# A change to a kernel

A Trainium2 kernel in Tile. Each change is traced through the code before it is run; then its result is given, and at the end why.

## The inputs

From the reference program:

~~~python
D_MODEL = 1024
BATCH = 1
SEQ = 256
DEPTH = 4
N_MIXERS = 3
NORM_EPS = 1e-6
HG_HEADS = 8
HG_DK = D_MODEL // HG_HEADS
HG_DV = D_MODEL // HG_HEADS
HG_HK = HG_HEADS * HG_DK
HG_HV = HG_HEADS * HG_DV
HG_CHUNK = 16
FOX_HEADS = 16
FOX_DH = D_MODEL // FOX_HEADS
FOX_BLOCK = 128
SSM_DI = 2 * D_MODEL
SSM_HEADDIM = 64
SSM_HEADS = SSM_DI // SSM_HEADDIM
SSM_GROUPS = 8
SSM_STATE = 128
SSM_CONV = 4
SSM_CHUNK = 64
SSM_CONV_DIM = SSM_DI + 2 * SSM_GROUPS * SSM_STATE
SSM_IN = 2 * SSM_DI + 2 * SSM_GROUPS * SSM_STATE + SSM_HEADS
PEER_HEADS = 8
PEER_NKEYS = 128
PEER_EXPERTS = PEER_NKEYS * PEER_NKEYS
PEER_DKEY = 256
PEER_HALF = PEER_DKEY // 2
PEER_TOPK = 16
PEER_TOKEN_BLOCK = 128
N_HGRN = (DEPTH + 2) // 3
N_FOX = (DEPTH + 1) // 3
N_SSM = DEPTH // 3
kernel_name = 'hgrn2_fox_ssd_peer_interleaved_trunk'
_drawn_inputs = setup_inputs
def setup_inputs(seed: int = 0) -> dict:
    key = jax.random.key(seed)
    k = jax.random.split(key, 24)
    f32 = jnp.float32
    def nrm(i, shape, scale):
        return jax.random.normal(k[i], shape, f32) * scale
    dsc = D_MODEL ** -0.5
    dt0 = jnp.exp(jax.random.uniform(k[15], (N_SSM, SSM_HEADS), f32, math.log(1e-3), math.log(1e-1)))
    return {
        'x': nrm(0, (BATCH, SEQ, D_MODEL), 1.0),
        'norm_mix': 1.0 + nrm(1, (DEPTH, D_MODEL), 0.02),
        'norm_ffn': 1.0 + nrm(2, (DEPTH, D_MODEL), 0.02),
        'norm_final': 1.0 + nrm(3, (D_MODEL,), 0.02),
        'hgrn_lb_logits': nrm(4, (DEPTH, HG_HK), 0.5),
        'hgrn_w_in': nrm(5, (N_HGRN, D_MODEL, 2 * HG_HK + 2 * HG_HV), dsc),
        'hgrn_gnorm': 1.0 + nrm(6, (N_HGRN, HG_DV), 0.02),
        'hgrn_w_out': nrm(7, (N_HGRN, HG_HV, D_MODEL), HG_HV ** -0.5),
        'fox_w_in': nrm(8, (N_FOX, D_MODEL, 3 * D_MODEL + FOX_HEADS), dsc),
        'fox_b_f': jax.random.uniform(k[9], (N_FOX, FOX_HEADS), f32, 1.0, 6.0),
        'fox_w_out': nrm(10, (N_FOX, D_MODEL, D_MODEL), dsc),
        'ssm_w_in': nrm(11, (N_SSM, D_MODEL, SSM_IN), dsc),
        'ssm_conv_w': nrm(12, (N_SSM, SSM_CONV, SSM_CONV_DIM), SSM_CONV ** -0.5),
        'ssm_conv_b': nrm(13, (N_SSM, SSM_CONV_DIM), 0.02),
        'ssm_dt_bias': dt0 + jnp.log(-jnp.expm1(-dt0)),
        'ssm_a_log': jnp.log(jax.random.uniform(k[14], (N_SSM, SSM_HEADS), f32, 1.0, 16.0)),
        'ssm_d': 1.0 + nrm(16, (N_SSM, SSM_HEADS), 0.1),
        'ssm_gnorm': 1.0 + nrm(17, (N_SSM, SSM_DI), 0.02),
        'ssm_w_out': nrm(18, (N_SSM, SSM_DI, D_MODEL), SSM_DI ** -0.5),
        'peer_w_q': nrm(19, (DEPTH, D_MODEL, PEER_HEADS * PEER_DKEY), dsc),
        'peer_keys': nrm(20, (DEPTH, PEER_HEADS, 2, PEER_NKEYS, PEER_HALF), PEER_HALF ** -0.5),
        'peer_u': nrm(21, (DEPTH, PEER_EXPERTS, D_MODEL), dsc),
        'peer_v': nrm(22, (DEPTH, PEER_EXPERTS, D_MODEL), 0.05),
    }
def setup_inputs(seed=0):
    import zlib
    import numpy as np
    out = dict(_drawn_inputs(seed))
    spreads = {}
    factors = {'norm_ffn': 7.294, 'norm_final': 3.001, 'hgrn_gnorm': 2.963, 'ssm_gnorm': 3.658}
    for name, (base, spread) in spreads.items():
        noise = np.random.default_rng([zlib.crc32(name.encode()), seed]).standard_normal(out[name].shape)
        drawn = base * np.exp(spread * noise) if base else spread * noise
        out[name] = __import__('jax').numpy.asarray(drawn.astype(out[name].dtype))
    for name, factor in factors.items():
        out[name] = (out[name] * factor).astype(out[name].dtype)
    return out
~~~

## The kernel

This version passes the check below. Parts that the changes do not touch are left out, as marked.

~~~python
from contextlib import ExitStack
from itertools import chain
import numpy as np
import concourse.bass as bass
import concourse.tile as tile
from concourse import mybir
from concourse._compat import with_exitstack
F32 = mybir.dt.float32
BF16 = mybir.dt.bfloat16
I32 = mybir.dt.int32
U32 = mybir.dt.uint32
U8 = mybir.dt.uint8
AF = mybir.ActivationFunctionType
OP = mybir.AluOpType
AX = mybir.AxisListType
P = 128
T = 256
D = 1024
DC = D // P
DEPTH = 4
EPS = 1e-6
UNIT = 2048
HALF = UNIT // 2
TOPK = 16
NQ = TOPK // 2
NGB = 7
# ... lines 27 to 37 stand in the diff
SPAN = 56
MOST = ((3.6, 2), (3.5, 2), (2.8, 2), (3.4, 2), (99, 0), (99, 0), (2.8, 2), (2.8, 2))
CONST = {}
def _constants():
    p = np.arange(P)[:, None]
    f = np.arange(P)[None, :]
    chunk_f = f // 32
    tri = (p <= f)
    tri256 = (p <= np.arange(256)[None, :])
    mid = chunk_f * 32 + 15
    rb = []
    rb.append(tri.astype(np.float32))
    rb.append(tri.astype(np.float32) - (p <= mid))
    cols = np.concatenate([np.arange(0, 32), np.arange(64, 96)])[None, :]
    rb.append(((p > cols) & (p < (cols // 32 + 1) * 32)).astype(np.float32))
    cols = np.arange(0, 64)[None, :]
    rb.append(((p > cols) & (p < 64)).astype(np.float32))
    cols = np.concatenate([np.arange(32, 64), np.arange(96, 128)])[None, :]
    rb.append(((p <= cols) & (p >= (cols // 32) * 32)).astype(np.float32))
# ... lines 57 to 66 stand in the diff
    off, arrs = 0, []
    for name, a in parts:
        a = np.ascontiguousarray(a.astype(np.float32))
# ... lines 70 to 76 stand in the diff
    a = w.reshape(c // 4, 4, P, n // 512, 512).transpose(3, 0, 2, 1, 4)
    return np.ascontiguousarray(a).reshape((n // 512) * (c // 4), P, UNIT)
def _out_units(w):
    k, n = w.shape
    c = k // P
    a = w.reshape(c // 4, 4, P, n // 512, 512).transpose(0, 3, 2, 1, 4)
    return np.ascontiguousarray(a).reshape((n // 512) * (c // 4), P, UNIT)
def _cols(v):
    return np.ascontiguousarray(v.reshape(-1, P).T)
def _rows(v):
    r = np.zeros((P, 32), np.float32)
    r[:, :v.shape[0]] = v[None]
    return r
PARAMS = {}
UNITS = {}
def _layout(x, norm_mix, norm_ffn, norm_final, hgrn_lb_logits, hgrn_w_in, hgrn_gnorm, hgrn_w_out,
            fox_w_in, fox_b_f, fox_w_out, ssm_w_in, ssm_conv_w, ssm_conv_b, ssm_dt_bias, ssm_a_log,
            ssm_d, ssm_gnorm, ssm_w_out, peer_w_q, peer_keys, peer_u, peer_v):
    a = {}
    a["x"] = np.ascontiguousarray(x.reshape(2, P, D))
    a["last"] = np.ascontiguousarray(norm_final[None])
    def cols(w, *cuts):
        return np.concatenate([w[:, c * 512:(c + 1) * 512] for c in cuts], axis=1)
    for j in range(2):
        a[f"hg{j}"] = np.concatenate([_in_units(cols(hgrn_w_in[j], 2, 3, 0, 1, 4, 5, 6, 7)), _out_units(hgrn_w_out[j])])
    w = fox_w_in[0]
    a["fox"] = np.concatenate([_in_units(cols(w, 4, 5, 0, 2, 1, 3)), _out_units(fox_w_out[0])])
    w2 = ssm_w_in[0]
    a["ssm"] = np.concatenate([_in_units(cols(w2, 8, 10, 4, 5, 9, 11, 6, 7, 0, 1, 2, 3)), _out_units(ssm_w_out[0])])
    for i in range(DEPTH):
        a["wq%d" % i] = _in_units(peer_w_q[i])
    def small(m):
        m = np.concatenate([m, np.zeros((m.shape[0], 32 - m.shape[1]), m.dtype)], axis=1)
# ... lines 110 to 122 stand in the diff
    off = 0
    for name, arr in parts:
# ... lines 125 to 131 stand in the diff
@with_exitstack
def trunk(ctx: ExitStack, tc: tile.TileContext, d: dict, out: bass.AP):
    nc = tc.nc
    SB = bass.MemoryType.PSUM
    cpool = ctx.enter_context(tc.tile_pool(name="c", bufs=1))
    rawp = ctx.enter_context(tc.tile_pool(name="raw", bufs=NRAW))
    wk2 = ctx.enter_context(tc.tile_pool(name="wk2", bufs=2))
    psp = ctx.enter_context(tc.tile_pool(name="ps", bufs=4, space=SB))
    pjp = ctx.enter_context(tc.tile_pool(name="pj", bufs=2, space=SB))
    accp = ctx.enter_context(tc.tile_pool(name="acc", bufs=2, space=SB))
    ctx.enter_context(tc.manual_schedule())
    ncst = sum(n for _, n in CONST.values())
    npar = sum(n for _, n in PARAMS.values())
# ... lines 145 to 151 stand in the diff
    for name, n in sizes:
        at_[name] = arena[:, o_:o_ + n]
        o_ += n
    HB = [at_["h0"], at_["h1"]]
# ... lines 156 to 164 stand in the diff
            def f(o, *a, **k):
                dve[0] += 0.17 + 0.00102 * max([o.free_size()] + [i.free_size() for i in a if hasattr(i, "free_size")])
                return getattr(nc.vector, name)(o, *a, **k)
            return f
    vec = Vector()
    tm = vec.tensor_tensor
    stt = vec.scalar_tensor_tensor
    ghosts = (AF.Copy, AF.Identity, AF.Square, AF.Tanh)
    table = [None]
    def act(o, i, f, **k):
        if f not in ghosts:
            table[0] = f
        nc.scalar.activation(o, i, f, **k)
    def C(name):
        o, n = CONST[name]
        return cst[:, o:o + n]
    def PR(name):
# ... lines 182 to 192 stand in the diff
        pe[0] += max(0.27, 0.0017 * m.free_size())
        nc.tensor.matmul(o, w, m, start=start, stop=stop)
# ... lines 195 to 198 left out
    def hidden(s):
        return HB[(s - 1) % 2 if s else 0][:, 0:D]
    def spare_of(s):
        return HB[s % 2 if s else 1]
    def middle(kind):
        at = [len(EARLY[kind]) * UNIT]
        most = MIX - len(LATE[kind]) * UNIT
        def al(n):
            o = at[0]
            at[0] += n
            assert at[0] <= most, (kind, at[0], most)
            return mix[:, o:o + n]
        return al
    def outer(kind, t):
        at = [0 if t else MIX - len(LATE[kind]) * UNIT]
        most = len(EARLY[kind]) * UNIT if t else MIX
        def al(n):
            o = at[0]
            at[0] += n
            assert at[0] <= most, (kind, at[0], most)
            return mix[:, o:o + n]
# ... lines 220 to 226 stand in the diff
        else:
            return None
        return mix[:, o:o + UNIT]
# ... lines 230 to 233 left out
    for l in range(DEPTH):
        nm = ("hg%d" % (l // 3), "fox", "ssm", "hg%d" % (l // 3))[l]
        n = UNITS[KIND[l] if KIND[l] != "ssd" else "ssm"]
        for t in range(2):
# ... lines 238 to 244 stand in the diff
    asked = {("early", 0), ("soon", 0), ("late", 0), ("next", 0)}
    for u in range(28, len(stream)):
        t, l, i, where = places[u]
        if where is not None and not t:
            k = KIND[l]
            token = ("early" if i in EARLY[k] else "soon" if i in SOON[k] else "next" if i in NEXT[k] else "late"), l
            if token not in asked:
                asked.add(token)
                order.append(token)
        order.append(u)
    over = set()
    order.reverse()
    raws = {}
    pos = [0, 0]
    def loads():
        while order:
            u = order[-1]
            if u == "rest":
                nc.sync.dma_start(cst, d["const"])
                nc.sync.dma_start(par, d["par"])
            elif u == "keys":
                nc.sync.dma_start(keys, d["keys"][0].rearrange("p (g k) -> p g k", g=16))
# ... lines 267 to 279 left out
                    r = rawp.tile([P, UNIT], F32, name="raw")
# ... lines 281 to 305 left out
    def out_project(nm, yT, acc):
        n = len(yT)
        for g in range(n // 4):
            for e in range(2):
                if g == 0:
                    acc.append(pjp.tile([P, 512], F32, name="pj"))
# ... lines 312 to 315 left out
    later = deferred.append
# ... lines 317 to 327 left out
    class Plan:
# ... lines 329 to 343 left out
        def run(self, most, ahead):
            units = sorted(self.units, key=lambda u: u[0])
            units.reverse()
            for n in range(max(self.slots) + 1):
# ... lines 348 to 350 left out
                def due(m):
# ... lines 352 to 368 left out
    def turned(src, use, n=4):
        b = bank().rearrange("p (c t) -> p c t", c=4)
        for c in range(n):
            turn(b[:, c], src[:, c * P:(c + 1) * P])
        later(lambda: use(b))
    def normed(h, t, acc, row, xn, alone=False):
# ... lines 375 to 379 left out
        def add(e):
            if not alone:
                tm(h[:, es[e]], acc[e], h[:, es[e]], op=OP.add)
            elif e:
                vec.tensor_copy(h[:, es[e]], acc[e])
            else:
                nc.scalar.copy(h[:, es[e]], acc[e])
# ... lines 387 to 394 left out
        def scale():
            vec.reciprocal(r, r)
            for e in range(2):
# ... lines 398 to 405 left out
                else:
                    vec.tensor_scalar(xn[:, es[e]], h[:, es[e]], r, None, op0=OP.mult)
        def weighed(q, b):
            c = slice(4 * q, 4 * q + 4)
            tm(xT[:, c], b, weights[:, 8 * row + 4 * q:8 * row + 4 * q + 4].unsqueeze(2).to_broadcast([P, 4, P]), op=OP.mult)
        both = [lambda e=e: square(e) for e in range(2)]
        if last and t:
            both.insert(0, lambda: act(spare, eps, AF.Sqrt))
            for e in range(2):
                both.insert(2 + 2 * e, lambda e=e: tm(row[:, es[e]], src[e], row[:, es[e]], op=OP.mult))
            both.insert(3, lambda: vec.tensor_scalar(st[:, 3:4], st[:, 0:1], 1.0 / D, EPS, op0=OP.mult, op1=OP.add))
        elif acc is not None:
            adds = [lambda e=e: add(e) for e in range(2)]
            if alone:
                yield from slot(lambda: deferred.extend(adds))
# ... lines 421 to 424 left out
        yield from slot(lambda: deferred.extend(both))
        for f in (root, scale):
            yield from slot(lambda: later(f))
        if not last:
            yield from slot(*(lambda q=q: turned(xn[:, es[q]], lambda b: weighed(q, b)) for q in range(2)))
# ... lines 430 to 436 stand in the diff
        S = S.rearrange("p (h v) -> p h v", h=8)
        LB, OMLB = SG, LF
# ... lines 439 to 441 left out
        AT = al(D).rearrange("p (h t) -> p h t", h=8)
        V, KD = al(D), al(D)
        QE = KD.rearrange("p (h v) -> p h v", h=8)
        Y = [LF[:, q * 512:(q + 1) * 512] for q in range(2)]
        yT = K.rearrange("p (c t) -> p c t", c=8)
        ms = wk2.tile([P, 2, 4], F32, name="ms")
        rb = C("rb")
# ... lines 449 to 460 stand in the diff
            vec.tensor_reduce(w[:, :, 5:6], w[:, :, 0:4], axis=AX.X, op=OP.add)
            vec.tensor_reduce(w[:, :, 6:7], w[:, :, 1:l + 1], axis=AX.X, op=OP.add)
            vec.reciprocal(w[:, :, 5:6], w[:, :, 5:6])
            tm(w[:, :, 7:8], w[:, :, 6:7], w[:, :, 5:6], op=OP.mult)
            for q in range(2):
                b = bank()
                for k in range(4):
                    mm(b[:, k * P:(k + 1) * P], w[:, q * 4 + k, 7:8].to_broadcast([P, P]), ident, True, True)
                nc.scalar.copy(LB[:, sl[q]], b)
                act(OMLB[:, sl[q]], b, AF.Identity, scale=-1.0, bias=1.0)
        def blank():
            nc.gpsimd.memset(AT.rearrange("p h t -> p (h t)"), 0.0)
        def forget(g):
            act(K[:, sl[g]], ub.pop("f%d" % g), AF.Sigmoid)
        def bounded(g):
            if j:
                tm(K[:, sl[g]], K[:, sl[g]], OMLB[:, sl[g]], op=OP.mult)
                tm(K[:, sl[g]], K[:, sl[g]], LB[:, sl[g]], op=OP.add)
        def logs():
            act(LF, K, AF.Ln)
        def inputs():
            vec.tensor_scalar(K, K, -1.0, 1.0, op0=OP.mult, op1=OP.add)
# ... lines 483 to 500 left out
        def keys_turn(q):
            def factors(bk):
                tm(KM, bk, EI, op=OP.mult)
                for i, c in ((0, 0), (1, 2)):
                    tm(KX[:, :, i * 32:i * 32 + 32], bk[:, :, c * 32:c * 32 + 32],
                       E4[:, :, 256 + i * 32:256 + i * 32 + 32], op=OP.mult)
                tm(KX[:, :, 64:128], bk[:, :, 0:64], E4[:, :, 320:384], op=OP.mult)
            turned(K[:, sl[q]], factors)
        def queries_factors(q):
            qt = QT[:, q * 4:q * 4 + 4]
            tm(QM, qt, E4[:, :, P:2 * P], op=OP.mult)
            for i, c in ((0, 0), (1, 2)):
                tm(QX[:, :, i * 32:i * 32 + 32], qt[:, :, c * 32 + 32:c * 32 + 64],
                   E4[:, :, 384 + i * 32:384 + i * 32 + 32], op=OP.mult)
            tm(QX[:, :, 64:128], qt[:, :, 64:128], E4[:, :, 448:512], op=OP.mult)
            if t == 1:
                tm(QE[:, q * 4:q * 4 + 4], qt, E4[:, :, 0:P], op=OP.mult)
        def intra(q):
            ba = bank().rearrange("p (h n) -> p h n", h=4)
            for k in range(4):
                mm(ba[:, k], KM[:, k], QM[:, k], True, True)
                for i, c in ((0, 0), (1, 2)):
# ... lines 523 to 529 stand in the diff
                hs = slice((q * 4 + k) * P, (q * 4 + k + 1) * P)
                mm(b[:, k * P:(k + 1) * P], KD[:, hs], V[:, hs], True, True)
            later(lambda: nc.scalar.copy(S[:, q * 4:q * 4 + 4], b.rearrange("p (h v) -> p h v", h=4)))
        def heads_out(q):
            b = ob[q] = bank()
            for k in range(4):
                hh = q * 4 + k
                hs = slice(hh * P, (hh + 1) * P)
                o = b[:, k * P:(k + 1) * P]
                mm(o, AT[:, hh], V[:, hs], True, t == 0)
                if t:
                    mm(o, QE[:, hh], S[:, hh], False, True)
            later(lambda: act(TM, b, AF.Square))
        def heads_mean(q):
            vec.tensor_reduce(ms[:, q], TM.rearrange("p (h n) -> p h n", h=4), axis=AX.X, op=OP.add)
            act(ms[:, q], ms[:, q], AF.Sqrt, scale=1.0 / P, bias=eps)
        def heads_scale(q):
            vec.reciprocal(ms[:, q], ms[:, q])
            tm(Y[q].rearrange("p (h n) -> p h n", h=4), ob.pop(q).rearrange("p (h n) -> p h n", h=4),
               ms[:, q].unsqueeze(2).to_broadcast([P, 4, P]), op=OP.mult)
        def gates(g):
            sg, b = SG[:, sl[g]], ub.pop("g%d" % g)
            act(sg, b, AF.Tanh, scale=0.5)
            gate_in[g] = b
        def gated(g):
# ... lines 555 to 564 stand in the diff
            p.at(14, free, ("soon", l))
        p.halves(range(16), project(nm, ub, ["f0", "f1", "q0", "q1", "v0", "v1", "g0", "g1"]))
        p.at(0, bounds)
# ... lines 568 to 611 left out
    def log1p_exp(z, w):
# ... lines 613 to 615 left out
        vec.tensor_scalar(w[1], w[0], 2.0, None, op0=OP.add)
        vec.reciprocal(w[1], w[1])
        tm(w[0], w[0], w[1], op=OP.mult)
        tm(w[1], w[0], w[0], op=OP.mult)
        yield
        vec.tensor_scalar(w[2], w[1], 1.0 / 17, None, op0=OP.mult)
        for k in range(7, 0, -1):
            if k == 3:
                yield
            stt(w[2], w[2], 1.0 / (2 * k + 1), w[1], op0=OP.add, op1=OP.mult)
        yield
        stt(w[2], w[2], 1.0, w[0], op0=OP.add, op1=OP.mult)
    def small_proj(w_, bias, use, mem):
        z, *w = (mem[:, i * 32:i * 32 + 32] for i in range(4))
        wv = w_.rearrange("p (c n) -> p c n", c=DC)
        def first():
            b = bank()
            for c in range(DC):
                mm(b[:, 0:32], xT[:, c], wv[:, c], c == 0, c == DC - 1)
            later(lambda: tm(z, b[:, 0:32], PR(bias), op=OP.add))
        def steps():
            yield from log1p_exp(z, w)
            use(z, w[2])
            yield
        return first, steps()
# ... lines 641 to 646 stand in the diff
        al = outer("fox", t)
        if t:
            V.append(al(D))
            KT.append(al(D))
        KT = [k.rearrange("p (b t) -> p b t", b=8) for k in KT]
        QT = al(8 * P).rearrange("p (b t) -> p b t", b=8)
        SC = [al(512).rearrange("p (i s) -> p i s", i=2) for _ in range(4)]
# ... lines 654 to 656 left out
        nk = 1 + t
        ub, sts, acc = {}, {}, []
        def forget(z, w):
            lf = LF[:, t]
            vec.tensor_scalar(lf, z, 0.0, -1.0, op0=OP.min, op1=OP.mult)
            stt(lf, w, 2.0, lf, op0=OP.mult, op1=OP.add)
        gate = small_proj(wf, "bf", forget, gmem)
        def values(g):
            nc.scalar.copy(V[t][:, g * 512:(g + 1) * 512], ub.pop("v%d" % g))
        def queries(g):
            act(TM[0], ub.pop("q%d" % g), AF.Copy, scale=0.125)
        def queries_turn(g):
            turned(TM[0], lambda b: nc.scalar.copy(QT[:, 4 * g:4 * g + 4], b))
        def keys_(g):
            nc.scalar.copy(TM[1], ub.pop("k%d" % g))
        def keys_turn(g):
            turned(TM[1], lambda b: nc.scalar.copy(KT[t][:, 4 * g:4 * g + 4], b))
        def scores(j):
            bs = [bank() for _ in range(2)]
            for i, b in enumerate(bs):
                hh = 2 * j + i
                if t == 0:
                    mm(b[:, 0:P], LF[:, 0, hh:hh + 1].to_broadcast([P, P]), tri, True, False)
                else:
                    mm(b[:, 0:T], LF[:, 0, hh:hh + 1].to_broadcast([P, P]), tri256, True, False)
                    mm(b[:, P:T], LF[:, 1, hh:hh + 1].to_broadcast([P, P]), tri, False, False)
            for i, b in enumerate(bs):
                ps = slice(i * 64, i * 64 + 64)
                for s in range(nk):
                    mm(b[:, s * P:(s + 1) * P], QT[ps, j], KT[s][ps, j], False, s == nk - 1)
            later(lambda: shares(j, bs))
        def shares(j, bs):
# ... lines 689 to 695 stand in the diff
        def scaled(j):
            st, sc = sts.pop(j), SC[j % 4][:, :, 0:nk * P]
            vec.reciprocal(st[:, 2:4], st[:, 2:4])
            for i in range(2):
                vec.tensor_scalar(sc[:, i], sc[:, i], st[:, 2 + i:3 + i], None, op0=OP.mult)
        def scores_turn(j):
            sc = SC[j % 4]
            b = bank().rearrange("p (i s t) -> p i s t", i=2, s=2)
            for i in range(2):
                for s in range(nk):
                    turn(b[:, i, s], sc[:, i, s * P:(s + 1) * P])
            later(lambda: nc.scalar.copy(PT[j % 2][:, :, 0:nk], b[:, :, 0:nk]))
        def out_heads(j):
            b = bank()
            for s in range(nk):
                for i in range(2):
                    hs = slice((2 * j + i) * 64, (2 * j + i + 1) * 64)
                    mm(b[i * 64:i * 64 + 64, 0:P], V[s][:, hs], PT[j % 2][:, i, s], s == 0, s == nk - 1)
            later(lambda: nc.scalar.copy(YT[:, j], b[:, 0:P]))
        p = Plan()
        p.halves(range(12), project("fox", ub, ["v0", "v1", "q0", "k0", "q1", "k1"]))
# ... lines 717 to 725 left out
        for j in range(8):
# ... lines 727 to 729 left out
            p.pe(n + 2, scores_turn, j, us=0.3 * nk)
            p.pe(n + 3, out_heads, j, us=0.53 * nk)
        gen = out_project("fox", [YT[:, i] for i in range(8)], acc)
        p.halves([16, 17, 21], gen, False)
        p.halves([22], gen)
        yield from p.run(*MOST[2 * l + t])
        carry["acc"] = acc
    def ssd(l, t, carry):
        al = middle("ssd")
# ... lines 739 to 747 stand in the diff
        UT = al(512)
        BT = al(8 * P).rearrange("p (b t) -> p b t", b=8)
# ... lines 750 to 754 left out
        LM = [al(T).rearrange("p (i s) -> p i s", i=2) for _ in range(3)]
        SM = [al(T).rearrange("p (i s) -> p i s", i=2) for _ in range(2)]
        CB = al(T).rearrange("p (g s) -> p g s", g=2)
        XT = al(16 * P).rearrange("p (b t) -> p b t", b=16)
        BK = YB[:, 0:T].rearrange("p (g s) -> p g s", g=2)
        Z = [m[:, 0:4].rearrange("p b t -> p (b t)") for m in (BT, CT)] + [u[:, 0:512] for u in UF]
        cw, cb = cwb[:, 0:128].rearrange("p (b w) -> p b w", w=4), cwb[:, 128:160]
        sd, sg = PR("sd"), PR("sg")
        ub, gate_in, sums, acc = {}, {}, {}, []
# ... lines 764 to 772 stand in the diff
            stt(DT, w, 2.0, DT, op0=OP.mult, op1=OP.add)
            stt(DA, DT, -1.0, ea, op0=OP.mult, op1=OP.mult)
        gate = small_proj(wdt, "dtb", steps, RR)
        def suffix():
            b = bank()
            mm(b[:, 0:32], tri if t else after, DA, True, True)
            later(lambda: act(suf, b[:, 0:32], AF.Exp))
# ... lines 780 to 786 left out
        def evac(k):
            nc.scalar.copy(UT, ub.pop(k))
        def evac_turn(k):
            u, c = U[k % 2], slice(col(k), col(k) + 4)
            later(lambda: vec.tensor_copy(u[:, :, 0:3], HALO[:, c]))
            turned(UT, lambda b: nc.scalar.copy(u[:, :, 3:131], b))
# ... lines 793 to 799 left out
        def taps(k, half):
# ... lines 801 to 905 left out
        heads = [13 + q for q in range(8)] + [15 + q for q in range(8, 16)]
        for j in range(4):
# ... lines 908 to 912 left out
            else:
                n = heads[4 * j + 3] + 1
# ... lines 915 to 917 left out
        for q, n in enumerate(heads):
# ... lines 919 to 931 left out
        gen2 = out_project("ssm", [XT[:, i] for i in range(16)], acc)
        for n in range(62, 78):
# ... lines 934 to 940 stand in the diff
        QB = spare_of(s)[:, 0:512]
# ... lines 942 to 956 stand in the diff
            b = pjp.tile([P, 512], F32, name="pj")
            ws = [raws[pos[1] // 4 + i][0].rearrange("p (k n) -> p k n", k=4) for i in range(2)]
            for hh in range(2):
                e, c = slice(hh * 256, hh * 256 + 256), slice(2 * hh, 2 * hh + 2)
                for k in range(DC):
                    mm(b[:, e], xT[:, k], ws[k // 4][:, k % 4, e], k == 0, k == DC - 1)
                yield from slot(lambda: later(lambda: nc.scalar.copy(QB[:, e], b[:, e])))
                yield from slot(lambda: turned(QB[:, e], lambda b: nc.scalar.copy(QT[:, c], b[:, 0:2]), n=2))
                sb = bank()
                for i in range(2):
                    mm(sb[:, i * P:(i + 1) * P], QT[:, 2 * hh + i], keys[:, 2 * hh + i], True, True)
                yield from slot(lambda: later(lambda: nc.scalar.copy(SS[:, hh], sb[:, 0:256].rearrange("p (c k) -> p c k", c=2))))
                scored.add((s, hh))
            for _ in range(8):
                quarter("wq%d" % l, lambda w: None)
        if not s:
            yield from alone()
# ... lines 974 to 976 left out
        for i, g in enumerate(gs):
            p.at(2 * i + 1, evac, g)
            p.pe(2 * i + 2, turns, g)
# ... lines 980 to 986 stand in the diff
            r = slice(8 * k, 8 * k + 8)
            for dv, di, src in chains:
                vec.max(dv[:, r], src)
            yield
            for dv, di, src in chains:
                vec.max_index(di[:, r], dv[:, r], src)
            yield
            if k == 0:
# ... lines 995 to 1005 stand in the diff
        af = wk2.tile([P, 2, TOPK], F32, name="af", bufs=1)
        cs = wk2.tile([P, TOPK * TOPK], F32, name="cs", bufs=1)
        eq = cs.bitcast(BF16).rearrange("p (c k j) -> p c k j", c=2, k=TOPK)
        cs = cs.rearrange("p (a b) -> p a b", a=TOPK)
        ix = wk2.tile([P, 2, NQ], I32, name="ix", bufs=4)
        gs = wk2.tile([P, 2, 2, NQ], F32, name="gs", bufs=4)
        gt = wk2.tile([P, 4], F32, name="gt")
        ig = wk2.tile([P, 2, TOPK], F32, name="ig")
# ... lines 1014 to 1016 left out
        def sums(n):
            o = cs[:, 0:n, 0:n] if n == TOPK else cs.rearrange("p a b -> p (a b)")[:, 0:n * n].rearrange("p (a b) -> p a b", a=n)
            tm(o, sv[:, 0, 0:n].unsqueeze(2).to_broadcast([P, n, n]), sv[:, 1, 0:n][:, None, :].to_broadcast([P, n, n]),
               op=OP.add)
# ... lines 1021 to 1037 left out
        if (s, hh) == (0, 0):
# ... lines 1039 to 1052 left out
            got[s, hh] = ix, gs, 4
# ... lines 1054 to 1060 left out
            vec.tensor_copy(sf[:, :, b], si[:, :, b])
            many = sums(TOPK)
# ... lines 1063 to 1066 left out
            act(ig[:, 1], ts, AF.Exp, bias=m, accum_out=z)
            parts(b, 4)
            yield from chosen(b, TOPK)
            for o, g, i, j in places:
                vec.tensor_copy(ix[o, g, 4:8], igv[i, 0, 4:8, j])
            vec.reciprocal(r, z)
            vec.tensor_scalar(ig[:, 1], ig[:, 1], r, None, op0=OP.mult)
# ... lines 1074 to 1081 stand in the diff
            parts(slice(0, TOPK), 4)
            vec.tensor_scalar(m, ts[:, 0:1], -1.0, None, op0=OP.mult)
            act(ig[:, 1], ts, AF.Exp, bias=m, accum_out=z)
            yield
            yield from chosen(slice(0, TOPK), TOPK)
            vec.reciprocal(r, z)
            vec.tensor_scalar(ig[:, 1], ig[:, 1], r, None, op0=OP.mult)
            yield
            for o, g, i, j in places:
                vec.tensor_copy(gs[o, g], igv[i, :, :, j])
# ... lines 1092 to 1107 stand in the diff
        for g in range(2):
            for e in range(2):
                b = bank()
                for c in range(4):
                    for j in range(2):
                        mm(b[j * 64:j * 64 + 64, c * P:(c + 1) * P], xT[:, 4 * e + c, g * 64:g * 64 + 64], ident, True, True)
                todo.append((XR[:, g, e * 512:(e + 1) * 512], b))
        return todo
    pairs = [(s, hh, q) for s, hh in heads for q in range(NQ)]
# ... lines 1117 to 1119 left out
    LAST = 2 * NQ * 8 * (STAGES - 1)
    END = [GB[(LAST + k) % NGB] for k in range(NGB)] + [mix[:, o:o + 2 * D] for o in range(3 * D, MIX - 2 * D + 1, 2 * D)]
    def buffer(n):
        return GB[n % NGB] if n < LAST else END[(n - LAST) % len(END)]
    def fetch(n):
        (s, hh, q), g = pairs[n // 2], n % 2
        nc.gpsimd.indirect_dma_start(buffer(n), None, d["uv"],
                                     bass.IndirectOffsetOnAxis(ap=got[s, hh][0][:, g, q:q + 1], axis=0))
    def known(i):
        s, hh, _ = pairs[i]
        return got[s, hh][2] if (s, hh) in got else 0
    def fetches(n):
        while sent[0] < 2 * len(pairs) and pairs[sent[0] // 2][2] < known(sent[0] // 2):
# ... lines 1133 to 1138 left out
    def dot(i, g):
        if g == 0:
            acts[i] = wk2.tile([P, 2, 2], F32, name="dots", bufs=4)
        u = buffer(2 * i + g)[:, 0:D]
        stt(u, u, 1.0, XR[:, g], op0=OP.mult, op1=OP.mult, accum_out=acts[i][:, 0, g:g + 1])
# ... lines 1144 to 1147 left out
        accs[s] = [accp.tile([P, 512], F32, name="acc") for _ in range(2)]
        for e in range(2):
            nc.tensor.matmul(accs[s][e], ident, hidden(s)[:, e * 512:(e + 1) * 512], start=True, stop=False)
# ... lines 1151 to 1157 stand in the diff
        s, hh, q = pairs[i]
        a = acts.pop(i)
        act(a[:, 1], a[:, 0], AF.Gelu)
        if i not in diags:
            gated_diagonals(i)
        dg = diags.pop(i)
        for g in range(2):
            act(dg[:, g], dg[:, g], AF.Copy, scale=a[:, 1, g:g + 1])
        if s and hh == 0 and q == 0:
# ... lines 1167 to 1169 left out
        for e in range(2):
            for g in range(2):
                v = buffer(2 * i + g)[:, D + e * 512:D + (e + 1) * 512]
                nc.tensor.matmul(accs[s][e][g * 64:g * 64 + 64], dg[:, g], v, start=False,
                                 stop=hh == 7 and q == NQ - 1)
        if i + 1 < len(pairs) and known(i + 1) > pairs[i + 1][2]:
            gated_diagonals(i + 1)
    mixers = {"hg": hgrn, "fox": fox, "ssd": ssd}
    def ready(s, acc):
        l, t = s // 2, s % 2
# ... lines 1180 to 1187 stand in the diff
        yield from mixers[KIND[l]](l, t, carry)
        if t and l + 1 < DEPTH:
# ... lines 1190 to 1192 left out
        norm = normed(h, t, carry["acc"], DEPTH + l, xn)
        if lone[0]:
            for _ in range(2):
                yield next(norm)
            for f in carry["late"]:
# ... lines 1198 to 1200 left out
            deferred.clear()
            warm(1, accp.tile([P, 512], F32, name="acc"), zeros)
# ... lines 1203 to 1205 left out
        yield from norm
        yield from queries(s)
        if t and l + 1 < DEPTH:
            free(("next", l + 1))
    def side(s):
        if s + 1 < STAGES:
            yield from ready(s + 1, accs.pop(s - 1) if s else None)
        else:
            nc.sync.dma_start(mix[:, 0:D], d["last"].to_broadcast([P, D]))
            yield from normed(hidden(s + 1), 0, accs.pop(s - 1), mix[:, 0:D], mix[:, D:2 * D], alone=True)
# ... lines 1216 to 1218 left out
    zeros = GB[4][:, 0:512]
    nc.vector.memset(zeros, 0.0)
    warm(3, accp.tile([P, 512], F32, name="acc"), zeros)
    act(spare, eps, AF.Sqrt)
    first = ready(0, None)
    for _ in range(2):
        next(first)
# ... lines 1226 to 1232 stand in the diff
    lone[0] = False
    while (0, 0) not in got:
        route_steps(1, 1)
    for o, b in repeated():
        nc.scalar.copy(o, b)
    while routed[0] < 1:
        route_steps(1, 1)
    begin(0)
    nc.sync.dma_start(hidden(1), d["x"][1])
    while (0, 1) not in scored:
        next(first)
    next(first)
    for s in range(STAGES):
        work = side(s) if s else chain(first, side(0))
        state = {"open": False, "done": False, "pe": 0.0, "dve": 0.0, "cost": 0.0, "slot": 0}
        def products_(force=False):
# ... lines 1249 to 1253 left out
            state["done"] = r is work
            state["open"] = r is None
# ... lines 1256 to 1263 left out
        for i in range(64 * s, 64 * s + 64):
            new, end = i % 64 == 0 and s > 0, i % 64 == 63 and s + 1 < STAGES
            fetches(i)
            dot(i, 0)
            if end:
                for o, b in x[:2]:
                    nc.scalar.copy(o, b)
# ... lines 1271 to 1274 left out
            spread(i)
            if end:
# ... lines 1277 to 1287 stand in the diff
                x = repeated()
            if table[0] is not AF.Gelu:
# ... lines 1290 to 1293 left out
    for _ in normed(None, 1, accs.pop(STAGES - 1), mix[:, 0:D], mix[:, 2 * D:3 * D]):
        pass
def kernel(**inputs):
    import concourse.bacc as bacc
    from concourse.bass_utils import run_bass_kernel_spmd
    arrays = _layout(**{k: np.asarray(v) for k, v in inputs.items()})
    nc = bacc.Bacc("TRN2", target_bir_lowering=False, num_devices=1, dynamic_dma_scratch_size=2048)
    aps = {k: nc.dram_tensor("in_" + k, a.shape, mybir.dt.from_np(a.dtype), kind="ExternalInput").ap()
           for k, a in arrays.items()}
    out = nc.dram_tensor("out_0", (T, D), F32, kind="ExternalOutput").ap()
# ... lines 1304 to 1306 left out
    return r.results[0]["out_0"].reshape(1, T, D)
~~~

## The check

Each version is built for the chip and then run in the instruction-level simulator with its race detector on. The run must end, and the outputs must be finite and agree with the reference within bounds. A version can fail by a data race, a semaphore race, a deadlock, NaN or inf, wrong values, a read of memory that it has not written, or a refusal by the build. The simulator fills memory that was never written with NaN and refuses most reads of bytes that still belong to an earlier tile. Tile gives a tile its slot at its first write; tiles of one tag take their slots in the order in which the code first writes them, while other ready work may be reordered; a deadlock over slots is found when the kernel is built.

## Change 1, to the kernel above

~~~diff
--- before.py
+++ after.py
@@ -27,11 +27,11 @@
 NRAW = 2
 STAGES = 2 * DEPTH
 KIND = ("hg", "fox", "ssd", "hg")
-EARLY = {"hg": (0, 2, 4, 5, 8, 12, 16), "fox": (0, 4, 8, 2, 10, 6), "ssd": (0, 4, 8, 6, 29, 16)}
+EARLY = {"hg": (0, 2, 4, 5, 8, 12, 16, 10), "fox": (0, 4, 8, 2, 10, 6, 15), "ssd": (0, 4, 8, 6, 29, 16, 21)}
 LATE = {"hg": (25, 19, 21, 23, 27), "fox": (17, 19, 21, 12, 14), "ssd": (33, 35, 37, 39, 26)}
 SOON = {"hg": (19, 21), "fox": (), "ssd": ()}
 NEXT = {"hg": (), "fox": (12, 14), "ssd": (26,)}
-MIDDLE = {"hg": D + P, "fox": 64 + 2 * D + P + T, "ssd": 64 + 192 + 32 + 2 * D + 96 + T + T}
+MIDDLE = {"hg": D, "fox": 64 + 2 * D + P + T + 2 * T, "ssd": 64 + 192 + 32 + 2 * D + 96 + T + T}
 TURN = 8 * 131
 MIX = max((len(EARLY[k]) + len(LATE[k])) * UNIT + MIDDLE[k] for k in MIDDLE)
 SIDE = (100, 100, 100, 100, 100, 100, 100, 1.8)
@@ -57,10 +57,8 @@
     cols = np.arange(64, 128)[None, :]
     rb.append(((p <= cols) & (p >= 64)).astype(np.float32))
     parts = [
-        ("tri256", tri256),
-        ("neg256", np.concatenate([np.zeros((P, P)), np.where(tri.T, 0.0, -1e30)], axis=1)),
+        ("rb", np.concatenate(rb, axis=1)),
         ("after", (p > f)),
-        ("rb", np.concatenate(rb, axis=1)),
         ("iota", np.broadcast_to(np.arange(TOPK)[None, :], (P, TOPK))),
         ("mean128", np.full((P, 1), 1.0 / 128)),
     ]
@@ -70,7 +68,9 @@
         CONST[name] = (off, a.shape[1])
         off += a.shape[1]
         arrs.append(a)
-    return np.ascontiguousarray(np.concatenate(arrs, axis=1))
+    wide = [tri256, np.zeros((P, P)), np.where(tri.T, 0.0, -1e30)]
+    return (np.ascontiguousarray(np.concatenate(arrs, axis=1)),
+            np.ascontiguousarray(np.concatenate(wide, axis=1).astype(np.float32)))
 def _in_units(w):
     k, n = w.shape
     c = k // P
@@ -110,13 +110,11 @@
         return np.ascontiguousarray(m.reshape(DC, P, 32).transpose(1, 0, 2)).reshape(P, DC * 32)
     a["keys"] = np.ascontiguousarray(peer_keys.transpose(0, 4, 1, 2, 3)).reshape(DEPTH, P, UNIT)
     a["uv"] = np.concatenate([peer_u.reshape(-1, D), peer_v.reshape(-1, D)], axis=1)
-    a["gn"] = np.ascontiguousarray(hgrn_gnorm)
     a["wf"], a["wdt"] = small(w[:, 3072:3088]), small(w2[:, 6144:6176])
     parts = [
         ("lbl", np.ascontiguousarray(hgrn_lb_logits.reshape(DEPTH, 8, P).transpose(2, 1, 0)).reshape(P, 32)),
-        ("bf", _rows(fox_b_f[0])), ("dtb", _rows(ssm_dt_bias[0])), ("alog", _rows(ssm_a_log[0])),
-        ("cw", np.ascontiguousarray(ssm_conv_w[0].reshape(4, 32, P).transpose(2, 1, 0)).reshape(P, 128)),
-        ("cb", _cols(ssm_conv_b[0])), ("sg", _cols(ssm_gnorm[0])),
+        ("bf", _rows(fox_b_f[0])), ("dtb", _rows(ssm_dt_bias[0])),
+        ("gn", np.ascontiguousarray(hgrn_gnorm.T)), ("sg", _cols(ssm_gnorm[0])),
         ("sd", _cols(np.repeat(ssm_d[0], 64))),
     ]
     a["first"] = np.concatenate([np.eye(P, dtype=np.float32)] + [_cols(v) for v in (*norm_mix, *norm_ffn)], axis=1)
@@ -125,7 +123,10 @@
         PARAMS[name] = (off, arr.shape[1])
         off += arr.shape[1]
     a["par"] = np.ascontiguousarray(np.concatenate([q for _, q in parts], axis=1))
-    a["const"] = _constants()
+    a["const"], a["wide"] = _constants()
+    a["taps"] = np.ascontiguousarray(np.concatenate(
+        [np.ascontiguousarray(ssm_conv_w[0].reshape(4, 32, P).transpose(2, 1, 0)).reshape(P, 128), _cols(ssm_conv_b[0]),
+         _rows(ssm_a_log[0])], axis=1))
     for name in ("hg0", "fox", "ssm"):
         UNITS[name[:3].rstrip("0")] = a[name].shape[0]
     return a
@@ -145,7 +146,7 @@
     cst = cpool.tile([P, ncst], F32, name="cst")
     par = cpool.tile([P, npar], F32, name="par")
     fst = cpool.tile([P, P + 8 * 2 * DEPTH], F32, name="fst")
-    sizes = (("h0", TURN), ("h1", TURN), ("xT", D), ("XR", 2 * D), ("keys", UNIT), ("SS", 2048), ("mix", MIX),
+    sizes = (("h0", TURN), ("h1", TURN), ("xT", D), ("XR", 2 * D), ("keys", UNIT), ("SS", 1024), ("mix", MIX),
              ("gb", NGB * 2 * D))
     arena = cpool.tile([P, sum(n for _, n in sizes)], F32, name="arena")
     at_, o_ = {}, 0
@@ -156,9 +157,11 @@
     xT = at_["xT"].rearrange("p (c t) -> p c t", c=DC)
     XR = at_["XR"].rearrange("p (g n) -> p g n", g=2)
     keys = at_["keys"].rearrange("p (g k) -> p g k", g=16)
-    SS = at_["SS"].rearrange("p (h c k) -> p h c k", h=8, c=2)
+    SS = at_["SS"].rearrange("p (h c k) -> p h c k", h=4, c=2)
     GB = [at_["gb"][:, i * 2 * D:(i + 1) * 2 * D] for i in range(NGB)]
     mix = at_["mix"]
+    spot = mix[:, 7 * UNIT:8 * UNIT]
+    S0 = spot[:, 0:HALF].rearrange("p (h c k) -> p h c k", h=4, c=2)
     dve = [0.0]
     class Vector:
         def __getattr__(self, name):
@@ -182,11 +185,11 @@
         o, n = PARAMS[name]
         return par[:, o:o + n]
     ident, weights = fst[:, 0:P], fst[:, P:]
-    tri256, after = C("tri256"), C("after")
-    tri = tri256[:, 0:P]
+    after = C("after")
+    tri = C("rb")[:, 0:P]
     eps = cpool.tile([P, 1], F32, name="eps")
     spare = cpool.tile([P, 1], F32, name="spare")
-    trimask = cpool.tile([P, 4, P], U8, name="trimask")
+    trimask = cpool.tile([P, P], U8, name="trimask")
     m64 = cpool.tile([P, 64], F32, name="m64")
     pe = [0.0]
     def mm(o, w, m, start, stop):
@@ -220,7 +223,7 @@
         return al
     def place(l, i):
         kind = KIND[l]
-        if i in EARLY[kind]:
+        if i in EARLY[kind] and (l or i != EARLY[kind][7]):
             o = EARLY[kind].index(i) * UNIT
         elif i in LATE[kind]:
             o = MIX - (len(LATE[kind]) - LATE[kind].index(i)) * UNIT
@@ -238,7 +241,7 @@
             stream += [(nm, i) for i in range(n)]
             stream += [("wq%d" % l, i) for i in range(8)]
             places += [(t, l, i, place(l, i)) for i in range(n + 8)]
-    homes = {1: GB[0], 3: GB[1], 6: GB[2], 7: GB[3], 9: GB[5], 10: GB[6], 11: at_["SS"], 13: at_["XR"], 17: GB[0],
+    homes = {1: GB[0], 3: GB[1], 6: GB[2], 7: GB[3], 9: GB[5], 10: GB[6], 11: spot, 13: at_["XR"], 17: GB[0],
              18: GB[1], 20: GB[2], 22: GB[6]}
     order = [0, 1, 2, "rest", 3, 4, 5, 6, 7, 8, 9, 10, 11, 12, 13, 14, 15, 16, 17, 18, 20, 22, "keys", "factors", 19, 21,
              24, "heads", 23, 25, "states", 26, 27]
@@ -430,7 +433,7 @@
     def hgrn(l, t, carry):
         j = l // 3
         al = middle("hg")
-        K, S, gn = carry["xn"], al(D), al(P)
+        K, S = carry["xn"], al(D)
         al = outer("hg", t)
         LF, SG = al(D), al(D)
         QT = SG.rearrange("p (h t) -> p h t", h=8)
@@ -449,12 +452,10 @@
         ub, ob, gate_in, acc = {}, {}, {}, []
         sl = [slice(g * 512, (g + 1) * 512) for g in range(2)]
         def bounds():
-            if t == 0:
-                nc.sync.dma_start(gn, d["gn"][j:j + 1].to_broadcast([P, P]))
             if not j:
                 return
             e = PR("lbl").rearrange("p (h l) -> p h l", l=DEPTH)
-            w = wk2.tile([P, 8, 8], F32, name="lbw", bufs=1)
+            w = K[:, 0:64].rearrange("p (a b) -> p a b", a=8)
             vec.tensor_reduce(w[:, :, 4:5], e, axis=AX.X, op=OP.max)
             tm(w[:, :, 0:4], e, w[:, :, 4:5].to_broadcast([P, 8, 4]), op=OP.subtract)
             act(w[:, :, 0:4], w[:, :, 0:4], AF.Exp)
@@ -523,7 +524,7 @@
                     mm(ba[c * 32:c * 32 + 32, k, c * 32 + 32:c * 32 + 64], KX[:, k, i * 32:i * 32 + 32],
                        QX[:, k, i * 32:i * 32 + 32], True, True)
                 mm(ba[0:64, k, 64:128], KX[:, k, 64:128], QX[:, k, 64:128], True, True)
-            later(lambda: vec.copy_predicated(AT[:, q * 4:q * 4 + 4], trimask, ba))
+            later(lambda: vec.copy_predicated(AT[:, q * 4:q * 4 + 4], trimask[:, None, :].to_broadcast([P, 4, P]), ba))
         def state(q):
             b = bank()
             for k in range(4):
@@ -555,10 +556,8 @@
             sg = SG[:, sl[g]]
             stt(sg, sg, 1.0, gate_in.pop(g), op0=OP.add, op1=OP.mult)
             stt(Y[g], Y[g], 0.5, SG[:, sl[g]], op0=OP.mult, op1=OP.mult)
-            y4 = Y[g].rearrange("p (h n) -> p h n", h=4)
-            tm(y4, y4, gn[:, None, :].to_broadcast([P, 4, P]), op=OP.mult)
         def heads_turn(q):
-            turned(Y[q], lambda b: nc.scalar.copy(yT[:, 4 * q:4 * q + 4], b))
+            turned(Y[q], lambda b: act(yT[:, 4 * q:4 * q + 4], b, AF.Copy, scale=PR("gn")[:, j:j + 1]))
         p = Plan()
         nm = "hg%d" % j
         if l and not t:
@@ -641,6 +640,7 @@
     def fox(l, t, carry):
         al = middle("fox")
         wf = al(T)
+        tri256, neg256 = al(T), al(T)
         LF = al(64).rearrange("p (t n) -> p t n", t=2)
         KT, V = [al(D)], [al(D)]
         gmem = al(P)
@@ -689,7 +689,7 @@
             sc = SC[j % 4][:, :, 0:nk * P]
             st = sts[j] = wk2.tile([P, 4], F32, name="fst", bufs=4)
             for i, b in enumerate(bs):
-                tm(sc[:, i], b[:, 0:nk * P], C("neg256")[:, T - nk * P:T], op=OP.add)
+                tm(sc[:, i], b[:, 0:nk * P], neg256[:, T - nk * P:T], op=OP.add)
             vec.tensor_reduce(st[:, 0:2], sc, axis=AX.X, op=OP.max, negate=True)
             for i in range(2):
                 act(sc[:, i], sc[:, i], AF.Exp, bias=st[:, i:i + 1], accum_out=st[:, 2 + i:3 + i])
@@ -739,9 +739,8 @@
         UF = spare_of(2 * l + t)
         UF = [UF[:, i * 4 * 131:(i + 1) * 4 * 131] for i in range(2)]
         U = [u.rearrange("p (b t) -> p b t", b=4) for u in UF]
-        wdt, RR = al(T), al(T)
-        DT, DA = al(32), al(32)
-        cwb, ea, suf = al(160), al(32), al(32)
+        wdt, cwb, ea, RR = al(T), al(160), al(32), al(T)
+        DT, DA, suf = al(32), al(32), al(32)
         HALO = al(96).rearrange("p (b w) -> p b w", w=3)
         S = al(2 * D)
         al = outer("ssd", t)
@@ -764,9 +763,8 @@
         def setup():
             if t:
                 return
-            vec.tensor_scalar(cwb[:, 0:128], PR("cw"), 0.5, None, op0=OP.mult)
-            vec.tensor_scalar(cwb[:, 128:160], PR("cb"), 0.5, None, op0=OP.mult)
-            act(ea, PR("alog"), AF.Exp)
+            vec.tensor_scalar(cwb, cwb, 0.5, None, op0=OP.mult)
+            act(ea, ea, AF.Exp)
             vec.memset(HALO, 0.0)
         def steps(z, w):
             vec.tensor_scalar(DT, z, 0.0, None, op0=OP.max)
@@ -934,7 +932,9 @@
             p.half(n // 2, gen2, False)
         yield from p.run(*MOST[2 * l + t])
         carry["acc"] = acc
-    scored, got, routed = set(), {}, [0]
+    scored, got, routed, tops, over_tops = set(), {}, [0], {}, set()
+    def raw(s, hh):
+        return (S0 if s == 0 and hh > 3 else SS)[:, hh % 4]
     def queries(s):
         l = s // 2
         ub = {}
@@ -942,15 +942,22 @@
         QT = spare_of(s)[:, 512:D].rearrange("p (g t) -> p g t", g=4)
         def evac(g):
             nc.scalar.copy(QB, ub.pop(g))
+        due = []
         def turns(g):
             turned(QB, lambda b: nc.scalar.copy(QT, b))
+            due.append(g)
+        def free_for(g):
+            r, h = (s - 1, 2 * g + 4) if g < 2 else (s, 2 * g - 4)
+            return not s or all((r, h + i) in over_tops for i in range(2))
         def score(g):
-            assert s == 0 or routed[0] > 8 * (s - 1) + 2 * g + 1, (s, g, routed)
+            assert free_for(g), (s, g)
+            due.clear()
             b = bank()
             for i in range(4):
                 mm(b[:, i * P:(i + 1) * P], QT[:, i], keys[:, 4 * g + i], True, True)
             def use():
-                nc.scalar.copy(SS[:, 2 * g:2 * g + 2], b.rearrange("p (h c k) -> p h c k", h=2, c=2))
+                to = SS if s or g < 2 else S0
+                nc.scalar.copy(to[:, 2 * (g % 2):2 * (g % 2) + 2], b.rearrange("p (h c k) -> p h c k", h=2, c=2))
                 scored.update((s, 2 * g + i) for i in range(2))
             later(use)
         def alone():
@@ -980,7 +987,7 @@
             p.pe(2 * i + 3, score, g, us=1.05)
         for n, _ in enumerate(p.run(*MOST[s])):
             yield
-            while n % 2 and s and routed[0] < min(8 * s, 8 * s - 6 + len([1 for k in scored if k[0] == s])):
+            while n % 2 and due and not free_for(due[0]):
                 yield "wait"
     def top16(chains):
         for k in range(2):
@@ -995,11 +1002,19 @@
                 for dv, di, src in chains:
                     vec.match_replace(src, dv[:, r], src, -3.0e38)
                 yield
+    def tops_of(s, hh):
+        sv = wk2.tile([P, 2, TOPK], F32, name="sv", bufs=3)
+        sf = wk2.tile([P, 2, TOPK], F32, name="sf", bufs=3)
+        si = wk2.tile([P, 2, TOPK], U32, name="si", bufs=1)
+        tops[s, hh] = sv, sf, si
+        if (s, hh) == (0, 0):
+            return
+        yield from top16([(sv[:, c], si[:, c], raw(s, hh)[:, c]) for c in range(2)])
+        vec.tensor_copy(sf, si)
+        over_tops.add((s, hh))
     def route(s, hh):
         l = s // 2
-        sv = wk2.tile([P, 2, TOPK], F32, name="sv")
-        si = wk2.tile([P, 2, TOPK], U32, name="si", bufs=1)
-        sf = wk2.tile([P, 2, TOPK], F32, name="sf", bufs=1)
+        sv, sf, si = tops.pop((s, hh))
         ts = wk2.tile([P, TOPK], F32, name="ts")
         ti = wk2.tile([P, TOPK], U32, name="ti", bufs=1)
         ab = wk2.tile([P, 2, TOPK], U32, name="ab", bufs=1)
@@ -1074,8 +1089,6 @@
             for o, g, i, j in places:
                 vec.tensor_copy(gs[o, g, 1], igv[i, 1, :, j])
         else:
-            yield from top16([(sv[:, c], si[:, c], SS[:, hh, c]) for c in range(2)])
-            vec.tensor_copy(sf, si)
             every = sums(TOPK)
             yield
             yield from top16([(ts, ti, every)])
@@ -1092,16 +1105,27 @@
             vec.tensor_copy(ix, gs[:, :, 0])
         got[s, hh] = ix, gs, NQ
     heads = [(s, hh) for s in range(STAGES) for hh in range(8)]
-    cur = [None]
+    cur = [None, None]
+    jobs = []
+    for s_ in range(STAGES):
+        todo = [(f, s_, hh) for hh in range(8) for f in (tops_of, route)]
+        if s_:
+            todo[0:7] = [(tops_of, s_, 0), (tops_of, s_, 1), (tops_of, s_, 2), (route, s_, 0), (tops_of, s_, 3), (route, s_, 1),
+                         (route, s_, 2)]
+        jobs += todo
+    jobs.reverse()
     def route_steps(n, limit):
-        while n > 0 and routed[0] < min(limit, len(heads)):
+        while n > 0 and (cur[0] or jobs):
             if cur[0] is None:
-                if heads[routed[0]] not in scored:
+                f, s, hh = jobs[-1]
+                if f is tops_of and (s, hh) not in scored or f is route and routed[0] >= limit:
                     return
-                cur[0] = route(*heads[routed[0]])
+                jobs.pop()
+                cur[0] = f(s, hh)
+                cur[1] = f
             if next(cur[0], cur) is cur:
                 cur[0] = None
-                routed[0] += 1
+                routed[0] += cur[1] is route
             n -= 1
     def repeated():
         todo = []
@@ -1151,7 +1175,7 @@
     diags = {}
     def gated_diagonals(i):
         s, hh, q = pairs[i]
-        dg = diags[i] = wk2.tile([P, 2, 64], F32, name="dg", bufs=4)
+        dg = diags[i] = wk2.tile([P, 2, 64], F32, name="dg", bufs=3)
         for g in range(2):
             act(dg[:, g], m64, AF.Copy, scale=got[s, hh][1][:, g, 1, q:q + 1])
     def spread(i):
@@ -1180,8 +1204,9 @@
         h, xn = hidden(s), spare_of(s)[:, 0:D]
         carry = {"xn": xn}
         if not t and KIND[l] != "hg":
-            name = {"fox": "wf", "ssd": "wdt"}[KIND[l]]
-            nc.sync.dma_start(middle(KIND[l])(T), d[name])
+            al = middle(KIND[l])
+            for name, n in {"fox": (("wf", T), ("wide", 2 * T)), "ssd": (("wdt", T), ("taps", 192))}[KIND[l]]:
+                nc.sync.dma_start(al(n), d[name])
         yield from normed(h, t, acc, l, xn, alone=True)
         if s and t == 0:
             nc.sync.dma_start(keys, d["keys"][l].rearrange("p (g k) -> p g k", g=16))
@@ -1226,7 +1251,7 @@
     loads()
     for _ in range(6):
         next(first)
-    nc.vector.tensor_copy(trimask, tri[:, None, :].to_broadcast([P, 4, P]))
+    nc.vector.tensor_copy(trimask, tri)
     tm(m64, ident[:, 0:64], ident[:, 64:P], op=OP.add)
     while (0, 0) not in scored:
         next(first)
@@ -1277,11 +1302,12 @@
                 (_, b), (o, c) = x[2:]
                 nc.scalar.copy(x[2][0], b)
                 vec.tensor_copy(o, c)
-            route_steps(3 if i > 3 else 5, i // 8 + 3)
+            route_steps(5 if i < 4 else 4 if i % 64 > 47 else 3, i // 8 + 3)
             others()
             products_()
             if i % 64 == 62 and s + 1 < STAGES:
                 while not state["done"]:
+                    route_steps(1, i // 8 + 3)
                     others()
                     products_(True)
                 others()
~~~

### Trace

1. The diff in order.
- `EARLY` gains unit 10 (hg), 15 (fox), 21 (ssd). `MIDDLE` hg becomes D and fox gains 2T, so `MIX` moves.
- Constants: `tri256` and `neg256` leave `cst` for DRAM array `wide`, and `rb` comes first.
- Parameters: `cw`, `cb`, `alog` go to DRAM array `taps`; `gn` enters `par` transposed.
- `SS` shrinks to 4 heads, and `spot`/`S0` sit at `mix[7U:8U]`. `trimask` becomes [P,P].
- `place` skips hg's eighth entry in layer 0, and home 11 becomes `spot`.
- hgrn: `gn` tile and DMA removed, `lbw` becomes `K[:, 0:64]`, mask broadcast, gain moved to `heads_turn`.
- fox and ssd: middle layouts and in-place setup.
- queries: `due`, `free_for`. `tops_of` is split from `route`; `sv`/`sf` take 3 bufs, and `jobs` is new.
- `dg` takes 3 bufs; `ready` gets new DMAs; step counts change.

2. Mix layout. U = 2048.
- hg: 13*2048+1024 = 27648. fox: 12*2048+3008 = 27584. ssd: 12*2048+2944 = 27520. `MIX` = 27648, and LATE starts at 27648-10240 = 17408.
- hg middle is 16384..17408, exactly full with `S`, now that `gn` is gone.
- fox middle is 14336..17344: wf 256, 512 wide, LF 64, KT and V 2048, gmem 128 = 3008.
- ssd: 256+160+32+256+96+96+2048 = 2944, ending at 17280. All fit.

3. SBUF bytes. Is there room?
- Arena words: 2096+1024+2048+2048+1024+27648+14336 = 50224, or 200896 B. Before it was 197312 B, so +3584.
- With 32-byte padding: `cst` 4704 to 2656 (-2048), `par` 1280 to 544 (-736), `trimask` -384, `lbw` -256, `dg` -512, `sv` +128, `sf` +256. The net is +32 B.
- After side: arena 200896, cst 2656, par 544, fst 768, eps and spare 64, trimask 128, m64 256, raw 16384, and visible wk2 tags near 5.4 KB, giving about 227.1 KB.
- The Trainium skill gives 224 KiB active per partition, 229376 B; less the 2048 B scratch named in `kernel` that is 227328. Roughly 200 B remain. Tags in left-out lines cannot be counted, so a small risk stays.

4. Do the new EARLY slots survive to t=1?
- `outer` at t=0 asserts at most 5U. hg and ssd allocate the same list at both t, so t=1 reaches at most 5U. fox adds 2D at t=1, at most 6U.
- fox and ssd slot 6 starts at 6U, hg slot 7 at 7U. No overlay reaches them.
- Slot 7 of hg in layer 3 covers the old ssd middle. It may load only after ssd t=1 ends; the older code's slot 6 had the same relation to the ssd middle at 6U. The `early` release itself is in left-out lines after the mixer.

5. `spot` in layer 0. Unit 10 gets `place` None at l=0 and keeps GB[6] at t=0. Unit 11 is read from `spot` by stage 0's projections, before `queries(0)` writes `S0`. Stage 1's hgrn stays below 5U or at 8U and up, so `S0` survives. The next writer of 7U is the wf/wide DMA in `ready(2)`, issued in stage 1's side. By then tops (0,4)..(0,7) were traced, because stage 0 needed their routes. Closed.

6. SS ring. For s=1, g=0 asks for tops (0,4),(0,5); g=1 for (0,6),(0,7); g=2 for (1,0),(1,1); g=3 for (1,2),(1,3). `(0,0)` never joins `over_tops`, but no call asks for it. Slots 0..1 at s=2, g=0 last held (1,4),(1,5), which are exactly those asked. Reads and writes use the same `hh % 4`, and stage 0 heads 4..7 use `S0` on both sides.

7. Can the wait hang? Job order for s+1 is t0 t1 t2 r0 t3 r1 r2 r3 t4 and on.
- At i = 64s+62 the limit is 8s+10. r0 needs routed 8s+8 below it, true, so t3 is reachable; t2 needs only g=1's scores, and g=3 needs t2 and t3.
- The inner `while not state["done"]` now calls `route_steps(1, ...)`, so it progresses.
- Finishing requires t3, which follows r0, so `got[s+1, 0]` exists at the stage change.

8. Is `score`'s assert guarded? `turns` appends to `due` at slot 2i+2 and `score` runs at 2i+3, with the check at odd yields. Sorted by slot, score(g) precedes turns(g+1), so `due.clear()` drops nothing pending. Whether every `turns` is followed by an odd yield before its score rests on left-out lines of `Plan.run`; the older test also used odd yields.

9. Slots. `sv`/`sf`: live at most t0,t1,t2; r0 finishes before t3 takes the first slot. Later t4 comes after r3. `si` with one buffer is read by `tensor_copy(sf, si)` inside `tops_of`; for (0,0) it is first written in its route, which finishes before t(0,1). `dg`: `gated_diagonals(i + 1)` follows pair i's matmuls, so two are in play and three buffers suffice.

10. hgrn values. `gn` is (128,2), partition = value dim. After the turn, partition of each head block is that dim, so `scale=PR("gn")[:, j:j+1]` is the same product as before. An ACTIVATE takes a [128,1] scale and a PSUM input by the Trainium skill (ScalarE: Activation LUTs). `w` in `K`: `xn` was turned before the mixer starts, and `bounds` reads `w` in its own matmuls before `forget` writes K from the first projection. The writes to one arena tile are ordered by tracked overlap.

11. Masks and tables. `rb`'s first 128 columns are `tri`. The mask's zero-step middle dimension matches shape [P,4,P], and it stays within dim-0 partitions. `wide` is tri256 (256), zeros (128), mask (128): `neg256[:, 128:256]` at t=0 is the diagonal mask. `taps` is 128+32+32 = 192 and lands on `cwb` 160 and `ea` 32 after wdt; the halving and Exp run only at t=0 and the results persist. DMA pieces are contiguous with the `al` order.

12. Last stage. END's range is 3072..25600 in steps of 2048, the final buffer ending at 27648 = `MIX`. In bounds; the fetch limit is in left-out lines.

13. Weighing. No printed line leads to a failure. The riskiest new access is the score ring reused at `hh % 4`, closed by `assert free_for(g)` with `over_tops` added after the last read. Remaining doubts are the space margin and the yield parity, either of which would stop the build. The forecast is a pass.

Verdict before the run: it passes the check (chance of passing: 79 in 100).

### Result

The version passed the check.

## Why change 1 passed

A near version deadlocked:

~~~text
DeadlockException: Deadlock detected!
Tile sv_2553 (needed by I-2556, InstMax from kernel.py::170) is waiting for a slot of tag 'sv' (without tag= or offset=, a tile's tag is its name) of pool 'wk2' (bufs=3); all of that tag's slots are held by sv_2405, sv_2443, sv_2516.
If the tiles on a line above must be live at the same time, raise bufs= for their tag or give some of them another tag.
  line 1329, in kernel: with tile.TileContext(nc) as tc:
~~~

From that version to this one:

~~~diff
--- before.py
+++ after.py
@@ -1111,5 +1111,6 @@
         todo = [(f, s_, hh) for hh in range(8) for f in (tops_of, route)]
         if s_:
-            todo[0:8] = [(f, s_, hh) for f in (tops_of, route) for hh in range(4)]
+            todo[0:7] = [(tops_of, s_, 0), (tops_of, s_, 1), (tops_of, s_, 2), (route, s_, 0), (tops_of, s_, 3), (route, s_, 1),
+                         (route, s_, 2)]
         jobs += todo
     jobs.reverse()
~~~

The weakest place is the number of `sv` tiles alive at once. After stage 0, `tops_of` first writes one per head, and `route` for that head still reads it (`sums` reads `sv[:, 0, 0:n]`), so a slot stays held until that route.

With `bufs=3`, the fourth top in a stage must come after the first route. The passing order gives t0, t1, t2, r0, t3, r1, r2, r3. At most three are live: r0 frees t0's slot for t3, and t4 follows r3.

The near version used `todo[0:8] = [(f, s_, hh) for f in (tops_of, route) for hh in range(4)]`, giving t0, t1, t2, t3, r0 and on. Its message says sv_2553, needed by an InstMax, waits while sv_2405, sv_2443 and sv_2516 hold all three slots. These are likely t3 against t0, t1 and t2. r0, which would free a slot, is written after t3's `vec.max`.

The rule, that tiles of one tag take slots in code order and the build finds a slot cycle, comes from the check's text, and the message reports such a wait. `sf` also has three buffers and is held until the route, but its first write, `vec.tensor_copy(sf, si)`, comes after `vec.max` has written `sv`; the message names only `sv`. That build gave no program.

On a chip. No chip run of this version is shown, and a pass in the simulator leaves that open.

The trace in hindsight. Step 9 decided it: t0 to t2 fill the three slots, and r0 finishes before t3 takes one; step 7 had the job order. Recounting agrees with `MIX` 27648, the arena's 200896 B and the net +32 B. In step 3 the printed tags sum to about 227008 B, near the trace's 227.1 KB. The result settles that the space fits and that neither the `score` assert nor the wait loop stopped this build. Step 4 (the `early` release), step 8 (`Plan.run`), step 12 (the fetch limit) and part of step 3 rested on left-out lines. Step 13 ranked the score ring as riskiest; the near run shows that the `sv` order has no slot to spare.

To carry over. When a job is split so that one part fills a tile and a later part reads it on the same engine, and that engine's order is fixed by `manual_schedule`, list the parts in issue order and count the tiles filled but not yet consumed; the count must never exceed that tag's `bufs`.
